# A change to a kernel

A Trainium2 kernel in Tile. Each change is traced through the code before it is run; then its result is given, and at the end why.

## The inputs

From the reference program:

~~~python
D_MODEL = 1024
BATCH = 1
SEQ = 256
DEPTH = 1
MOBA_HEAD_DIM = 64
MOBA_HEADS = (D_MODEL // 2) // MOBA_HEAD_DIM
MOBA_WIDTH = MOBA_HEADS * MOBA_HEAD_DIM
MOBA_BLOCK = 256
MOBA_TOPK = 3
Q_BLOCK = 128
GLA_HEADS = 4
GLA_VAL_DIM = (D_MODEL // 2) // GLA_HEADS
GLA_KEY_DIM = GLA_VAL_DIM // 2
GLA_VWIDTH = GLA_HEADS * GLA_VAL_DIM
GLA_KWIDTH = GLA_HEADS * GLA_KEY_DIM
GLA_GATE_RANK = 16
GLA_GATE_TAU = 16.0
GLA_CHUNK = 64
MIX_WIDTH = MOBA_WIDTH + GLA_VWIDTH
IN_COLS = 3 * MOBA_WIDTH + 2 * GLA_KWIDTH + 2 * GLA_VWIDTH + GLA_GATE_RANK
D_FF = 256 * ((8 * D_MODEL // 3 + 255) // 256)
CONV_WIDTH = 3
ROPE_THETA = 10000.0
EPS = 1e-6
kernel_name = "hymba_moba_gla_convglu"
_drawn_inputs = setup_inputs
def setup_inputs(seed: int = 0) -> dict:
    key = jax.random.key(seed)
    ks = jax.random.split(key, 16)
    f32 = jnp.float32
    D, L = D_MODEL, DEPTH
    nrm = lambda k, shape, fan: jax.random.normal(k, shape, f32) * (fan ** -0.5)
    return {
        "x": jax.random.normal(ks[0], (BATCH, SEQ, D), f32),
        "attn_norm_g": 1.0 + 0.02 * jax.random.normal(ks[1], (L, D), f32),
        "w_in": nrm(ks[2], (L, D, IN_COLS), D),
        "w_gate_up": nrm(ks[3], (L, GLA_GATE_RANK, GLA_KWIDTH), GLA_GATE_RANK),
        "b_gate": 0.1 * jax.random.normal(ks[4], (L, GLA_KWIDTH), f32),
        "gla_norm_g": 1.0 + 0.02 * jax.random.normal(ks[5], (L, GLA_HEADS, GLA_VAL_DIM), f32),
        "w_out": nrm(ks[6], (L, MIX_WIDTH, D), MIX_WIDTH),
        "ffn_norm_g": 1.0 + 0.02 * jax.random.normal(ks[7], (L, D), f32),
        "w_ffn_up": nrm(ks[8], (L, D, 2 * D_FF), D),
        "conv_w": nrm(ks[9], (L, CONV_WIDTH, 2 * D_FF), CONV_WIDTH),
        "conv_b": 0.02 * jax.random.normal(ks[10], (L, 2 * D_FF), f32),
        "w_ffn_down": nrm(ks[11], (L, D_FF, D), D_FF),
        "final_norm_g": 1.0 + 0.02 * jax.random.normal(ks[12], (D,), f32),
    }
def setup_inputs(seed=0):
    import zlib
    import numpy as np
    out = dict(_drawn_inputs(seed))
    spreads = {}
    factors = {'attn_norm_g': 2.83,
     'b_gate': 3.184,
     'gla_norm_g': 6.462,
     'ffn_norm_g': 4.105,
     'conv_b': 4.192,
     'final_norm_g': 2.892}
    for name, (base, spread) in spreads.items():
        noise = np.random.default_rng([zlib.crc32(name.encode()), seed]).standard_normal(out[name].shape)
        drawn = base * np.exp(spread * noise) if base else spread * noise
        out[name] = __import__('jax').numpy.asarray(drawn.astype(out[name].dtype))
    for name, factor in factors.items():
        out[name] = (out[name] * factor).astype(out[name].dtype)
    return out
~~~

## The kernel

This version passes the check below.

~~~python
from contextlib import ExitStack
import numpy as np
import concourse.bass as bass
import concourse.tile as tile
from concourse import mybir
from concourse._compat import with_exitstack
F32 = mybir.dt.float32
F32R = mybir.dt.float32r
I32 = mybir.dt.int32
AF = mybir.ActivationFunctionType
ALU = mybir.AluOpType
D = 1024
S = 256
KT = 8
HM, HD = 8, 64
HG, DK, DV = 4, 64, 128
RANK = 16
WARM = 7
TAU = 16.0
DFF = 2816
NP = DFF // 128
EPS = 1e-6
NG = 256 + RANK + 256
LEVELS = [1, 2, 4, 8, 16, 32]
P_FG, P_BG, P_CW, P_CB = 0, 8, 10, 10 + 3 * 2 * NP
NPAR = P_CB + 2 * NP
@with_exitstack
def trunk_kernel(ctx: ExitStack, tc: tile.TileContext, xT_d, wG_d, w5_d, wo_d, up_d, dn_d,
                 par_d, gla_g_d, fin_g_d, wgu_d, cos_d, sin_d, causal_d, lvl_d, ident_d, out_d):
    nc = tc.nc
    V, A, T, DMA = nc.vector, nc.scalar, nc.tensor, nc.sync
    ctx.enter_context(tc.manual_schedule(engines={mybir.EngineType.PE}))
    const = ctx.enter_context(tc.tile_pool(name="const", bufs=1))
    ring = ctx.enter_context(tc.tile_pool(name="ring", bufs=1))
    main = ctx.enter_context(tc.tile_pool(name="main", bufs=1))
    ps_acc = ctx.enter_context(tc.tile_pool(name="ps_acc", bufs=4, space=bass.MemoryType.PSUM))
    ps_att = ctx.enter_context(tc.tile_pool(name="ps_att", bufs=4, space=bass.MemoryType.PSUM))
    def acc():
        return ps_acc.tile([128, 512], F32, name="acc")
    def att():
        return ps_att.tile([128, 512], F32, name="att")
    A.preload_act_table_set("natural_log_exp_and_others")
    par = const.tile([128, NPAR], F32, name="par")
    cos = const.tile([128, S], F32, name="cos")
    sin = const.tile([128, S], F32, name="sin")
    causal = const.tile([128, 256], F32, name="causal")
    lvl = const.tile([128, len(LEVELS), 32], F32, name="lvl")
    ident = const.tile([128, 128], F32, name="ident")
    id64 = const.tile([128, 64], F32, name="id64")
    wgu = const.tile([RANK, 256], F32, name="wgu")
    ones = const.tile([128, 128], F32, name="ones")
    eps = const.tile([128, 1], F32, name="eps")
    nc.gpsimd.memset(ones, 1.0)
    nc.gpsimd.memset(eps, EPS)
    warm = const.tile([128, 128], F32, name="warm")
    V.memset(warm, 0.0)
    wp = att()
    def warming(n, w):
        for _ in range(n):
            T.matmul(wp[:, :w], warm, warm[:, :w], start=True, stop=True)
    warming(WARM, 128)
    RAW, SPL = 4, 3
    class Slot:
        def __init__(self, src, n, pieces=1):
            self.src, self.n, self.piece = src, n, n // pieces
        def load(self):
            self.raw = ring.tile([128, 2048], F32, name="raw", bufs=RAW)
            for a in range(0, self.n, self.piece):
                DMA.dma_start(self.raw[:, a:a + self.piece], self.src[:, a:a + self.piece])
        def alloc(self):
            self.hi = ring.tile([128, 2048], F32R, name="hi", bufs=SPL)
            self.lo = ring.tile([128, 2048], F32R, name="lo", bufs=SPL)
        def split_hi(self, a, b):
            A.activation(self.hi[:, a:b], self.raw[:, a:b], AF.Copy)
        def split_lo(self, a, b):
            V.tensor_sub(self.lo[:, a:b], self.raw[:, a:b], self.hi[:, a:b])
            if b == self.n:
                load_next()
        def split(self, a, b):
            self.split_hi(a, b)
            self.split_lo(a, b)
        def view(self, w):
            k = self.n // w
            return (self.hi[:, :self.n].rearrange("p (k w) -> p k w", k=k),
                    self.lo[:, :self.n].rearrange("p (k w) -> p k w", k=k))
    def mm3(out, sh, sl, mh, ml, first, last, **kw):
        T.matmul(out, sh, mh, start=first, stop=False, **kw)
        T.matmul(out, sh, ml, start=False, stop=False, **kw)
        T.matmul(out, sl, mh, start=False, stop=last, **kw)
    steps = [(0, 0), (0, 1), (1, 0), (1, 1)] + [(0, k) for k in range(2, 8)] + [(1, k) for k in range(2, 8)]
    steps += [(g, k) for g in range(2, 6) for k in range(8)]
    slots = []
    for n in range(4):
        slots.append(Slot(wG_d[:, 2 * n:2 * n + 2, :].rearrange("p k w -> p (k w)"), 2 * NG))
        if n in (0, 3):
            slots.append(Slot(w5_d[0, 0][:, 1024 * (n // 3):1024 * (n // 3) + 1024], 1024, 1 + (n == 0)))
    for g in range(5):
        for h in range(g == 0, 2):
            slots.append(Slot(w5_d[g, h], 2048, 2 if g == 0 else 1))
    where = {}
    for k in range(KT):
        where[0, k] = (0, 2, 3, 4)[k // 2], k % 2
        where[1, k] = ((1, k), (5, k - 2), (6, k - 4))[min(k // 2, 2)]
        for g in range(2, 6):
            where[g, k] = 7 + 2 * (g - 2) + k // 4, k % 4
    for kh in range(2):
        for jg in range(2):
            slots.append(Slot(wo_d[kh, jg], 2048))
    ups = []
    for i in range(NP):
        ups.append(Slot(up_d[i], 2048))
    items = slots + ups
    nload = [0]
    def load_next():
        if nload[0] < len(items):
            items[nload[0]].load()
            nload[0] += 1
    xg = main.tile([128, KT + KT * S], F32, name="xg")
    pag = xg[:, :KT]
    xT = xg[:, KT:].rearrange("p (k t) -> p k t", k=KT)
    ah = main.tile([128, KT, S], F32R, name="ah", tag="ah")
    al = main.tile([128, KT, S], F32R, name="al", tag="al")
    xsqs = main.tile([128, KT, S], F32, name="xsqs", tag="mh")
    ml = main.tile([128, KT, S], F32R, name="ml")
    rsx = main.tile([128, 8], F32, name="rsx")
    slots[0].raw = ring.tile([128, 2048], F32, name="raw", bufs=RAW)
    def load_x(k0, k1):
        a, b = (KT + S * k0 if k0 else 0), KT + S * k1
        DMA.dma_start(xg[:, a:b], xT_d[:, a:b])
    load_x(0, 1)
    for a, b in ((0, 272), (272, NG), (NG, 2 * NG)):
        DMA.dma_start(slots[0].raw[:, a:b], slots[0].src[:, a:b])
        if b == NG:
            load_x(1, 2)
    nload[0] = 1
    load_next()
    load_x(2, 4)
    load_next()
    load_x(4, 8)
    load_next()
    def xsplit(k):
        A.activation(ah[:, k], xT[:, k], AF.Copy, scale=pag[:, k:k + 1])
        V.scalar_tensor_tensor(al[:, k], xT[:, k], pag[:, k:k + 1], ah[:, k],
                               op0=ALU.mult, op1=ALU.subtract)
    def rsqrt_t(r, ss, n, tmp):
        v, t = tmp
        V.tensor_scalar(v, ss, 1.0 / n, EPS, op0=ALU.mult, op1=ALU.add)
        A.activation(t, ss, AF.Ln, scale=1.0 / n, bias=eps)
        A.activation(r, t, AF.Exp, scale=-0.5)
        V.tensor_mul(t, r, r)
        V.scalar_tensor_tensor(t, t, -0.5, v, op0=ALU.mult, op1=ALU.mult)
        V.scalar_tensor_tensor(r, t, 1.5, r, op0=ALU.add, op1=ALU.mult)
    def rsqrt(r, ss, n, tmp):
        v, t = tmp
        V.tensor_scalar(v, ss, 1.0 / n, EPS, op0=ALU.mult, op1=ALU.add)
        V.tensor_scalar(t.bitcast(I32), v.bitcast(I32), 1, None, op0=ALU.logical_shift_right)
        yield
        V.tensor_scalar(r.bitcast(I32), t.bitcast(I32), -1.0, float(0x5F3759DF),
                        op0=ALU.mult, op1=ALU.add)
        for _ in range(3):
            V.tensor_mul(t, r, r)
            yield
            V.scalar_tensor_tensor(t, t, -0.5, v, op0=ALU.mult, op1=ALU.mult)
            V.scalar_tensor_tensor(r, t, 1.5, r, op0=ALU.add, op1=ALU.mult)
    ap_ = ctx.enter_context(ExitStack())
    at = ap_.enter_context(tc.tile_pool(name="attn", bufs=1))
    gqk = at.tile([128, 2, NG], F32, name="gqk")
    gqT = at.tile([128, 2, S], F32, name="gqT")
    gkT = at.tile([128, 2, S], F32, name="gkT")
    gk1 = at.tile([128, 2, S], F32, name="gk1")
    q1 = at.tile([128, 256], F32, name="q1")
    dec = [at.tile([128, 512 >> i], F32, name=f"dec{i}") for i in range(7)]
    q128 = at.tile([128, 2, 64], F32, name="q128")
    k128 = at.tile([128, 2, 64], F32, name="k128")
    ATd = at.tile([128, 8, 64], F32, name="ATd")
    AT = at.tile([128, 8, 128], F32, name="ATf")
    AT01 = at.tile([128, 4, 128], F32, name="AT01")
    wgs = at.tile([128, 256], F32R, name="wgs")
    lrs = at.tile([128, 2, 8, RANK], F32R, name="lrs")
    lrT = at.tile([128, S], F32R, name="lrT")
    nc.gpsimd.memset(AT[64:128, :, 0:64], 0.0)
    nc.gpsimd.memset(wgs.bitcast(F32), 0.0)
    nc.gpsimd.memset(lrs.bitcast(F32), 0.0)
    mqT = at.tile([128, 4, S], F32, name="mqT")
    mkT = at.tile([128, 4, S], F32, name="mkT")
    mv = at.tile([128, 2, 512], F32, name="mv")
    gv = at.tile([128, 2, 512], F32, name="gv")
    gr = at.tile([128, 2, 512], F32, name="gr")
    glag = at.tile([128, 512], F32, name="glag")
    sm = at.tile([128, 64], F32, name="sm")
    def rstd(tt):
        return rsx[:, tt:tt + 1]
    st = {}
    HALVES = (slice(0, 64), slice(64, 128))
    def xsq(n):
        A.activation(xsqs[:, 2 * n:2 * n + 2], xT[:, 2 * n:2 * n + 2], AF.Square)
    def xadd(n):
        V.tensor_add(xsqs[:, 0:2], xsqs[:, 0:2], xsqs[:, 2 * n:2 * n + 2])
    def xsum():
        s1 = at.tile([128, S], F32, name="s1")
        V.tensor_add(s1, xsqs[:, 0], xsqs[:, 1])
        st["s1"] = s1
        st["mh"] = main.tile([128, KT, S], F32R, name="mh", tag="mh")
    def xnorm():
        p = att()
        for tt in range(2):
            T.matmul(p[:, tt:tt + 1], st["s1"][:, tt * 128:(tt + 1) * 128], ones[:, 0:1],
                     start=True, stop=True)
        rsqrt_t(rsx[:, 0:2], p[:, 0:2], D, (rsx[:, 4:6], rsx[:, 6:8]))
    def xrow():
        p = att()
        for tt in range(2):
            T.matmul(p[:, tt * 128:(tt + 1) * 128], rstd(tt).to_broadcast([128, 128]), ident,
                     start=True, stop=True)
        for t in (cos, sin):
            V.tensor_mul(t, t, p[:, :S])
    def g_evac(tt):
        a, b = st["G"][tt]
        A.activation(gqk[:, tt, 0:272], a[:, :272], AF.Copy, scale=rstd(tt))
        A.activation(gqk[:, tt, 272:528], b[:, :256], AF.Copy, scale=rstd(tt))
    def g_wgs():
        for i in range(2):
            A.activation(wgs[32 * i:32 * i + RANK], wgu, AF.Copy)
        for i in range(2, 4):
            V.tensor_sub(wgs[32 * i:32 * i + RANK], wgu, wgs[0:RANK])
    def g_lr_split():
        lr = gqk[:, :, None, 256:272].to_broadcast([128, 2, 2, RANK])
        l4 = lrs.rearrange("p a (n two z) r -> p a n two z r", two=2, z=2)[:, :, :, :, 0]
        V.tensor_copy(l4[:, :, :, 0], lr)
        V.tensor_sub(l4[:, :, :, 1], lr, l4[:, :, :, 0])
    def g_transpose_lr():
        p = att()
        for tt in range(2):
            T.transpose(p[:, tt * 128:(tt + 1) * 128], lrs[:, tt].rearrange("p n r -> p (n r)").bitcast(F32), ident)
        A.activation(lrT, p[:, :S], AF.Copy)
    def g_transpose(which):
        p = att()
        o, dst, sc = ((0, gqT, DK ** -0.5), (272, gkT, 1.0))[which]
        for pr in range(2):
            for tt in range(2):
                c = pr * S + tt * 128
                T.transpose(p[:, c:c + 128], gqk[:, tt, o + pr * 128:o + (pr + 1) * 128], ident)
        A.activation(dst.rearrange("p a t -> p (a t)"), p, AF.Copy, scale=sc)
        if which:
            A.activation(gk1.rearrange("p a t -> p (a t)"), p, AF.Copy)
    def g_diag():
        dgp = at.tile([128, 2, 256], F32, name="e", bufs=2)
        V.scalar_tensor_tensor(dgp, gqk[:, :, 0:256], DK ** -0.5, gqk[:, :, 272:528],
                               op0=ALU.mult, op1=ALU.mult)
        V.tensor_add(id64, ident[:, 0:64], ident[:, 64:128])
        dg = at.tile([128, 2, 2, 2], F32, name="dg")
        for tt in range(2):
            V.tensor_reduce(dg[:, :, tt, :], dgp[:, tt].rearrange("p (a h d) -> p a h d", a=2, h=2),
                            axis=mybir.AxisListType.X, op=ALU.add)
        st["dg"] = dg.rearrange("p a b c -> p (a b c)")
    def g_diag2(i0):
        for i in range(i0, i0 + 4):
            A.activation(ATd[:, i], id64, AF.Copy, scale=st["dg"][:, i:i + 1])
    def g_gate_mm():
        st["z"] = [att()[:, :S] for _ in range(2)]
        for pr in range(2):
            T.matmul(st["z"][pr], wgs[:, pr * 128:(pr + 1) * 128], lrT, start=True, stop=True)
    def g_gate():
        z = st["z"]
        e = at.tile([128, 512], F32, name="e", bufs=2)
        mn = at.tile([128, 512], F32, name="d")
        for pr in range(2):
            b = par[:, P_BG + pr:P_BG + pr + 1]
            A.activation(e[:, pr * S:(pr + 1) * S], z[pr], AF.Abs, bias=b)
            V.tensor_scalar(mn[:, pr * S:(pr + 1) * S], z[pr], b, 0.0, op0=ALU.add, op1=ALU.min)
        A.activation(e, e, AF.Exp, scale=-1.0)
        A.activation(e, e, AF.Ln, bias=1.0)
        st["mn"], st["ln"] = mn, e
    def g_decay():
        V.tensor_sub(st["mn"], st["mn"], st["ln"])
        A.activation(dec[0], st["mn"], AF.Exp, scale=1.0 / TAU)
    gqf = gqT.rearrange("p a t -> p (a t)")
    gkf = gkT.rearrange("p a t -> p (a t)")
    def two(x, b):
        return x.rearrange("p (n two b) -> p n two b", two=2, b=b)
    def lvl_u(l):
        b = LEVELS[l]
        if l == 0:
            V.tensor_mul(q1, two(gqf, 1)[:, :, 1, 0], two(dec[0], 1)[:, :, 1, 0])
            V.tensor_mul(two(gqf, 1)[:, :, 0, 0], two(gqf, 1)[:, :, 0, 0], two(dec[0], 1)[:, :, 0, 0])
            return
        c = b // 2
        dc = two(dec[l - 1], 1)
        n = 512 // b
        q = q1.rearrange("p (n c) -> p n c", c=1) if l == 1 else two(gqf, c)[:, :, 1]
        V.tensor_mul(two(gqf, c)[:, :, 1], q, dc[:, :, 0].to_broadcast([128, n, c]))
        V.tensor_mul(two(gkf, c)[:, :, 0], two(gkf, c)[:, :, 0], dc[:, :, 1].to_broadcast([128, n, c]))
        V.tensor_mul(dec[l], dc[:, :, 0, 0], dc[:, :, 1, 0])
    def lvl_u64():
        c = 32
        dc = two(dec[5], 1)
        V.tensor_mul(two(gqf, c)[:, :, 1], two(gqf, c)[:, :, 1], dc[:, :, 0].to_broadcast([128, 8, c]))
        V.tensor_mul(two(gkf, c)[:, :, 0], two(gkf, c)[:, :, 0], dc[:, :, 1].to_broadcast([128, 8, c]))
        V.tensor_mul(dec[6], dc[:, :, 0, 0], dc[:, :, 1, 0])
        d6 = dec[6].rearrange("p (a b c) -> p a b c", a=2, b=2)
        V.tensor_mul(q128, gqT[:, :, 192:256], d6[:, :, 1, 0:1].to_broadcast([128, 2, 64]))
        V.tensor_mul(k128, gkT[:, :, 0:64], d6[:, :, 0, 1:2].to_broadcast([128, 2, 64]))
    def lvl_c(l, p, c):
        b = LEVELS[l]
        for g in range(4):
            for j in range(2):
                for h in range(2):
                    ps = slice(64 * h, 64 * h + 64)
                    a = g * 128 + 64 * j
                    q = q1[ps, a // 2:a // 2 + 32] if l == 0 else two(gqf[ps, a:a + 64], b)[:, :, 1]
                    k = gk1.rearrange("p a t -> p (a t)") if l == 0 else gkf
                    T.matmul(p[h][64 * j:64 * j + 64, c + 32 * g:c + 32 * g + 32], k[ps, a:a + 64], q,
                             start=True, stop=True)
        st["lv", l] = (p, c)
    def lvl_d_(l):
        b = LEVELS[l]
        p, c = st["lv", l]
        n = 32 // b
        for h in range(2):
            o = ATd.rearrange("p (g h) (n two b) -> p g h n two b", h=2, two=2, b=b)[:, :, h, :, 1, :]
            m = lvl[:, l].bitcast(I32).rearrange("p (n b) -> p n b", b=b)[:, None].to_broadcast([128, 4, n, b])
            V.copy_predicated(o, m, p[h][:, c:c + 128].rearrange("p (g n b) -> p g n b", g=4, b=b))
    def lvl_first():
        p = [att() for _ in range(2)]
        for l in range(2):
            lvl_c(l, p, 128 * l)
    def lvl_join():
        A.activation(AT[64:128, :, 64:128], ATd[64:128], AF.Copy)
        A.activation(AT[0:64, :, 0:64], ATd[0:64], AF.Copy)
    def lvl_last():
        p = [att() for _ in range(2)]
        for g in range(4):
            for h in range(2):
                ps = slice(64 * h, 64 * h + 64)
                T.matmul(p[h][0:64, g * 64:(g + 1) * 64], gkf[ps, g * 128:g * 128 + 64],
                         gqf[ps, g * 128 + 64:(g + 1) * 128], start=True, stop=True)
        for pr in range(2):
            for t, q in enumerate((gqT[:, pr, 128:192], q128[:, pr])):
                for j, k in enumerate((k128[:, pr], gkT[:, pr, 64:128])):
                    for h in range(2):
                        ps = slice(64 * h, 64 * h + 64)
                        c = 256 + pr * 128 + 64 * t
                        T.matmul(p[h][64 * j:64 * j + 64, c:c + 64], k[ps], q[ps], start=True, stop=True)
        st["last"] = p
    def lvl_last_d():
        for h in range(2):
            p = st["last"][h]
            A.activation(AT.rearrange("p (g h) t -> p g h t", h=2)[0:64, :, h, 64:128],
                         p[0:64, 0:256].rearrange("p (g t) -> p g t", g=4), AF.Copy)
            A.activation(AT01.rearrange("p (a h) t -> p a h t", h=2)[:, :, h],
                         p[:, 256:512].rearrange("p (a t) -> p a t", a=2), AF.Copy)
    def gv_evac(tt):
        A.activation(gv[:, tt], st["gv"][tt], AF.Copy, scale=rstd(tt))
    def gr_evac(tt):
        A.activation(gr[:, tt], st["r"][tt], AF.Silu, scale=rstd(tt))
    def g_av(tt):
        p = att()
        for h in range(HG):
            pr, hh = divmod(h, 2)
            o = p[:, h * DV:(h + 1) * DV]
            vs = slice(h * DV, (h + 1) * DV)
            if tt == 1:
                T.matmul(o, AT01[:, pr * 2 + hh], gv[:, 0, vs], start=True, stop=False)
            i = (pr * 2 + tt) * 2 + hh
            T.matmul(o, AT[:, i], gv[:, tt, vs], start=(tt == 0), stop=True)
        st["o", tt] = p
    def g_norm(tt):
        p = st["o", tt]
        c = 16 * tt
        jk = at.tile([128, 512], F32, name="e", bufs=2)
        for h in range(HG):
            A.activation(jk[:, h * DV:(h + 1) * DV], p[:, h * DV:(h + 1) * DV], AF.Square,
                         accum_out=sm[:, c + h:c + h + 1])
        rsqrt_t(sm[:, c + 4:c + 8], sm[:, c:c + 4], DV, (sm[:, c + 8:c + 12], sm[:, c + 12:c + 16]))
        y = at.tile([128, 512], F32, name="y", bufs=2)
        for h in range(HG):
            hs = slice(h * DV, (h + 1) * DV)
            V.scalar_tensor_tensor(y[:, hs], p[:, hs], sm[:, c + 4 + h:c + 5 + h], glag[:, hs],
                                   op0=ALU.mult, op1=ALU.mult)
        st["y", tt] = y
    def g_tail():
        for tt in range(2):
            g_norm(tt)
        for tt in range(2):
            gr_evac(tt)
            g_gated(tt)
    def g_gated(tt):
        y = st["y", tt]
        V.tensor_mul(y, y, gr[:, tt])
    def g_out():
        p = [att() for _ in range(2)]
        for tt in range(2):
            for h in range(HG):
                for r, rs in enumerate(HALVES):
                    c = 64 * (HG * tt + h)
                    T.transpose(p[r][:, c:c + 64], st["y", tt][rs, h * 128:(h + 1) * 128], ident[rs, rs])
        for r, rs in enumerate(HALVES):
            pv = p[r].rearrange("p (a h t) -> p a h t", a=2, h=HG)
            hi, lo = (x[:, 4:8].rearrange("p h (a t) -> p a h t", a=2)[:, :, :, rs] for x in (st["mh"], ml))
            A.activation(hi, pv, AF.Copy)
            V.tensor_sub(lo, pv, hi)
    def rope_a(which, n):
        qs = at.tile([128, 512], F32, name="qs", bufs=2)
        for i in range(4):
            a, b = 32 * i, 32 * (i ^ 1)
            A.activation(qs[a:a + 32], st["qk"[which]][n][b:b + 32], AF.Copy)
        st["rope", which, n] = qs.rearrange("p (a t) -> p a t", a=2)
    def rope_b(which, n):
        qs = st["rope", which, n]
        o = (mqT, mkT)[which][:, 2 * n:2 * n + 2]
        p = st["qk"[which]][n].rearrange("p (a t) -> p a t", a=2)
        V.tensor_tensor(o, p, cos[:, None, :].to_broadcast([128, 2, S]), op=ALU.mult)
        V.tensor_tensor(qs, qs, sin[:, None, :].to_broadcast([128, 2, S]), op=ALU.mult)
        V.tensor_add(o, o, qs)
    def mv_evac(tt):
        A.activation(mv[:, tt], st["v"][tt], AF.Copy, scale=rstd(tt))
    def m_scores(pr):
        p = [att() for _ in range(2)]
        lvl_c(pr + 2, p, 384)
        for c0, c1 in ((0, 128), (128, 384)):
            for j in range(2):
                for hh in range(2):
                    ps = slice(64 * hh, 64 * hh + 64)
                    a = c0 + 64 * j
                    T.matmul(p[hh][64 * j:64 * j + 64, c0:c1], mqT[ps, pr, a:a + 64], mkT[ps, pr, 0:c1 - c0],
                             start=True, stop=True)
        for hh in range(2):
            st["s", 2 * pr + hh] = p[hh]
    def m_max(h):
        p = st["s", h]
        mx = at.tile([128, 8], F32, name="mx", bufs=4)
        for i, (a, b) in enumerate(((0, 128), (128, 384))):
            V.tensor_tensor_reduce(p[:, a:b], p[:, a:b], causal[:, 256 - (b - a):], -(HD ** -0.5), 3e38,
                                   ALU.add, ALU.min, mx[:, i:i + 1])
        st["mx", h] = mx
    def m_exp(h):
        p, mx = st["s", h], st["mx", h]
        pe = at.tile([128, 384], F32, name="pe", bufs=4)
        for i, (a, b) in enumerate(((0, 128), (128, 384))):
            A.activation(pe[:, a:b], p[:, a:b], AF.Exp, bias=mx[:, i:i + 1], scale=-1.0,
                         accum_out=mx[:, 4 + i:5 + i])
        st["pe", h] = pe
    def m_div(h):
        mx, pe = st["mx", h], st["pe", h]
        V.reciprocal(mx[:, 6:8], mx[:, 4:6])
        A.activation(pe[:, 0:128], pe[:, 0:128], AF.Copy, scale=mx[:, 6:7])
        V.tensor_scalar(pe[:, 128:384], pe[:, 128:384], mx[:, 7:8], None, op0=ALU.mult)
    def m_pt(pr):
        p = [att() for _ in range(2)]
        for h in range(2):
            for c in range(3):
                for r, rs in enumerate(HALVES):
                    T.transpose(p[r][:, (3 * h + c) * 64:(3 * h + c) * 64 + 64],
                                st["pe", 2 * pr + h][rs, c * 128:(c + 1) * 128], ident[rs, rs])
        pt = at.tile([128, 2, 384], F32, name="pt", bufs=3)
        for r, rs in enumerate(HALVES):
            A.activation(pt.rearrange("p h (c t) -> p (h c) t", c=3)[:, :, rs],
                         p[r][:, :384].rearrange("p (n t) -> p n t", n=6), AF.Copy)
        st["pt", pr] = pt
    def m_av(n):
        p = att()
        for pr in (2 * n, 2 * n + 1):
            c = S * (pr % 2)
            for hh in range(2):
                h = 2 * pr + hh
                pt = st["pt", pr][:, hh]
                r = slice(64 * hh, 64 * hh + 64)
                vs = slice(64 * h, 64 * h + 64)
                T.matmul(p[r, c:c + S], mv[:, 0, vs], pt[:, 0:256], start=True, stop=False, skip_group_check=True)
                T.matmul(p[r, c + 128:c + 256], mv[:, 1, vs], pt[:, 256:384],
                         start=False, stop=True, skip_group_check=True)
        mh = st["mh"]
        pv = p.rearrange("p (a t) -> p a t", a=2)
        A.activation(mh[:, 2 * n:2 * n + 2], pv, AF.Copy)
        V.tensor_sub(ml[:, 2 * n:2 * n + 2], pv, mh[:, 2 * n:2 * n + 2])
    plan = {}
    def on(q, f, *a):
        plan.setdefault(q, []).append((f, a))
    def hi(n, *ps):
        for p in ps:
            if p == 0:
                slots[n].alloc()
            slots[n].split_hi(1024 * p, 1024 * p + 1024)
    def lo(n, *ps):
        for p in ps:
            slots[n].split_lo(1024 * p, 1024 * p + 1024)
    def do(*fs):
        for f, *a in fs:
            f(*a)
    for q, f in (
            (2, lambda: do((xsplit, 6), (xsplit, 7), (xsq, 3), (galloc, 6), (ghi, 6), (glo, 6), (ghi, 7), (glo, 7))),
            (4, lambda: do((xadd, 3), (xsum,), (hi, 5, 0), (lo, 5, 0), (hi, 6, 0))),
            (9.5, lambda: do((xnorm,), (lo, 6, 0))),
            (10, lambda: do((g_evac, 0), (g_evac, 1), (g_lr_split,), (hi, 6, 1), (lo, 6, 1))),
            (10.5, lambda: do((DMA.dma_start, lvl, lvl_d), (DMA.dma_start, causal, causal_d))),
            (11, lambda: do((xrow,), (g_wgs,), (hi, 7, 0))),
            (12.5, lambda: do((g_transpose_lr,), (g_transpose, 0), (g_transpose, 1), (lo, 7, 0), (g_diag,))),
            (13.5, lambda: do((g_gate_mm,), (g_gate,), (hi, 7, 1), (g_decay,), (lo, 7, 1), (hi, 8, 0))),
            (14.5, lambda: do((lvl_u, 0), (lo, 8, 0), (hi, 8, 1), (lvl_u, 1), (lo, 8, 1))),
            (16, lambda: do((rope_a, 0, 0), (rope_b, 0, 0), (rope_a, 0, 1), (rope_b, 0, 1), (hi, 9, 0), (lo, 9, 0), (hi, 9, 1), (lo, 9, 1))),
            (20, lambda: do((hi, 10, 0), (lo, 10, 0), (hi, 10, 1), (DMA.dma_start, glag, gla_g_d))),
            (24, lambda: do((lvl_first,), (lvl_u, 2), (rope_a, 1, 0), (rope_b, 1, 0), (rope_a, 1, 1), (rope_b, 1, 1), (lo, 10, 1), (hi, 11, 0), (lo, 11, 0), (g_diag2, 0), (g_diag2, 4))),
            (28.5, lambda: do((hi, 11, 1), (m_scores, 0), (m_max, 0), (m_exp, 0), (m_max, 1), (m_exp, 1), (lvl_u, 3), (m_div, 0), (m_div, 1), (lo, 11, 1), (lvl_d_, 2), (lvl_d_, 0), (lvl_d_, 1), (hi, 12, 0), (lo, 12, 0))),
            (32, lambda: do((hi, 12, 1), (m_scores, 1), (m_pt, 0), (m_max, 2), (m_exp, 2), (m_max, 3), (m_exp, 3), (lvl_u, 4), (m_div, 2), (m_div, 3), (lo, 12, 1), (lvl_d_, 3), (mv_evac, 0), (mv_evac, 1), (hi, 13, 0), (lo, 13, 0))),
            (35.5, lambda: do((hi, 13, 1), (m_scores, 2), (m_pt, 1), (m_max, 4), (m_exp, 4), (m_max, 5), (m_exp, 5), (lvl_u, 5), (m_div, 4), (m_div, 5), (lo, 13, 1), (lvl_d_, 4))),
            (36.5, lambda: do((hi, 14, 0), (lo, 14, 0))),
            (39, lambda: do((hi, 14, 1), (m_scores, 3), (m_pt, 2), (m_max, 6), (m_exp, 6), (m_max, 7), (m_exp, 7), (lvl_u64,), (lvl_d_, 5), (m_div, 6), (m_div, 7), (lvl_join,), (lo, 14, 1))),
            (40, lambda: do((gv_evac, 0), (gv_evac, 1), (hi, 15, 0), (lo, 15, 0))),
            (42, lambda: do((lvl_last,), (m_av, 0), (lvl_last_d,), (hi, 15, 1), (lo, 15, 1))),
            (43.5, lambda: do((m_pt, 3),)),
            (44, lambda: do((hi, 16, 0), (lo, 16, 0), (hi, 16, 1), (lo, 16, 1))),
            (45, lambda: do((m_av, 1),)),
            (46, lambda: do((g_av, 0), (g_av, 1))),
            (48, lambda: do((g_tail,), (hi, 17, 0), (lo, 17, 0), (hi, 17, 1), (lo, 17, 1))),
            (51, lambda: do((g_out,),)),
            (52, lambda: do((hi, 18, 0), (lo, 18, 0), (hi, 18, 1), (lo, 18, 1)))):
        on(q, f)
    ctx.enter_context(tc.manual_schedule(engines={mybir.EngineType.Activation, mybir.EngineType.DVE}))
    def galloc(k):
        if k % 2 == 0:
            slots[where[0, k][0]].alloc()
    def ghi(k):
        slots[where[0, k][0]].split_hi(NG * (k % 2), NG * (k % 2) + NG)
    def glo(k):
        slots[where[0, k][0]].split_lo(NG * (k % 2), NG * (k % 2) + NG)
    slots[0].alloc()
    V.tensor_copy(slots[0].hi[:, :272], slots[0].raw[:, :272])
    xsplit(0)
    slots[0].split_hi(272, NG)
    slots[0].split_lo(0, 272)
    slots[0].split_lo(272, NG)
    xsplit(1)
    ghi(1)
    glo(1)
    slots[1].alloc()
    slots[1].split(0, 512)
    xsq(0)
    slots[1].split(512, 1024)
    for dst, src in ((ident, ident_d), (cos, cos_d), (sin, sin_d), (par, par_d), (wgu, wgu_d)):
        DMA.dma_start(dst, src)
    for k in (2, 4):
        xsplit(k)
        xsplit(k + 1)
        xsq(k // 2)
        galloc(k)
        ghi(k)
        glo(k)
        ghi(k + 1)
        glo(k + 1)
        xadd(k // 2)
    def emit(q):
        for f, a in plan.get(q, []):
            f(*a)
    names = ["G", "q", "k", "v", "gv", "r"]
    for q, (g, k) in enumerate(steps):
        emit(q)
        if k == 0:
            if g == 0:
                st["G"] = [(acc(), att()) for _ in range(2)]
            else:
                st[names[g]] = [acc() for _ in range(2)]
        n, kk = where[g, k]
        h_, l_ = slots[n].view(512 if g else NG)
        if g in (1, 2):
            for pr in range(4):
                if pr == 2:
                    emit(q + 0.5)
                cs = slice(pr * 128, pr * 128 + 128)
                mm3(st[names[g]][pr // 2][:, (pr % 2) * S:(pr % 2 + 1) * S], h_[:, kk, cs], l_[:, kk, cs],
                    ah[:, k], al[:, k], k == 0 and pr % 2 == 0, k == KT - 1, skip_group_check=True)
            continue
        if g == 0:
            for i, (mov, sta) in enumerate(((h_, ah), (h_, al), (l_, ah))):
                if i == 1:
                    emit(q + 0.5)
                for c, (c0, c1) in enumerate(((0, 272), (272, 528))):
                    for tt in range(2):
                        T.matmul(st["G"][tt][c][:, :c1 - c0], sta[:, k, tt * 128:(tt + 1) * 128],
                                 mov[:, kk, c0:c1], start=k == 0 and i == 0, stop=k == KT - 1 and i == 2)
            continue
        for tt in range(2):
            if tt:
                emit(q + 0.5)
            sh = ah[:, k, tt * 128:(tt + 1) * 128]
            sl = al[:, k, tt * 128:(tt + 1) * 128]
            mm3(st[names[g]][tt], sh, sl, h_[:, kk], l_[:, kk], k == 0, k == KT - 1)
    hh_ = main.tile([128, KT, S], F32R, name="hh", tag="ah")
    hl_ = main.tile([128, KT, S], F32R, name="hl", tag="al")
    wacc = [acc() for _ in range(4)]
    sq = {}
    for q in range(48, 64):
        ph, j = divmod(q - 48, 8)
        emit(q)
        if q == 56:
            ctx.enter_context(tc.manual_schedule())
        o = wacc[j % 4][:, (j // 4) * S:(j // 4 + 1) * S]
        h_, l_ = slots[15 + 2 * ph + j // 4].view(512)
        cs = slice((j % 4) * 128, (j % 4 + 1) * 128)
        for kk in range(4):
            if kk == 2:
                emit(q + 0.5)
            k = 4 * ph + kk
            mm3(o, h_[:, kk, cs], l_[:, kk, cs], st["mh"][:, k], ml[:, k],
                ph == 0 and kk == 0 and j < 4, ph == 1 and kk == 3, skip_group_check=True)
        if ph == 1:
            if j == 0:
                ap_.close()
                ff = ctx.enter_context(tc.tile_pool(name="ffn", bufs=1, reuse_waits="tile"))
                sqs = ff.tile([128, KT, S], F32, name="sqs", tag="big")
            if j % 4 == 0:
                ups[j // 4].alloc()
            hT = xT
            piece = (j % 4 * 512, j % 4 * 512 + 512) if j < 6 else None
            if piece:
                ups[j // 4].split_hi(*piece)
            V.tensor_add(hT[:, j], o, xT[:, j])
            A.activation(hh_[:, j], hT[:, j], AF.Copy, scale=par[:, P_FG + j:P_FG + j + 1])
            if piece:
                ups[j // 4].split_lo(*piece)
            V.scalar_tensor_tensor(hl_[:, j], hT[:, j], par[:, P_FG + j:P_FG + j + 1], hh_[:, j],
                                   op0=ALU.mult, op1=ALU.subtract)
            A.activation(sqs[:, j], hT[:, j], AF.Square)
    downs = {}
    def dload(i):
        d = ff.tile([128, D], F32, name="draw", bufs=3)
        DMA.dma_start(d, dn_d[i])
        downs[i] = [d]
    def dhi(i):
        hi = ff.tile([128, D], F32R, name="dhi", bufs=4)
        lo = ff.tile([128, D], F32R, name="dlo", bufs=4)
        A.activation(hi, downs[i][0], AF.Copy)
        downs[i] += [hi, lo]
    def dlo(i):
        d, hi, lo = downs[i]
        V.tensor_sub(lo, d, hi)
    finb = ff.tile([128, D], F32, name="finb")
    rb = ff.tile([128, S], F32, name="rb")
    us = [ff.tile([128, 2, S + 2], F32, name=f"us{i}") for i in range(3)]
    for u in us:
        nc.gpsimd.memset(u[:, :, 0:2], 0.0)
    def ffn_stat_a():
        p = acc()
        for tt in range(2):
            T.matmul(p[:, tt:tt + 1], s1[:, tt * 128:(tt + 1) * 128], ones[:, 0:1], start=True, stop=True)
        rs = ff.tile([128, 8], F32, name="rs")
        st["rs"] = rs
        return rsqrt(rs[:, 0:2], p[:, 0:2], D, (rs[:, 2:4], rs[:, 4:6]))
    def ffn_stat_c():
        rs = st["rs"]
        p2 = acc()
        for tt in range(2):
            T.matmul(p2[:, tt * 128:(tt + 1) * 128], rs[:, tt:tt + 1].to_broadcast([128, 128]), ident,
                     start=True, stop=True)
        A.activation(rb, p2[:, :S], AF.Copy)
    upo, cv, gg = {}, {}, {}
    SPLIT_BANKS = (0, NP - 1)
    def up_alloc(i):
        if i in SPLIT_BANKS:
            upo[i] = [att()[:, :S], att()[:, :S]]
        else:
            p = att()
            upo[i] = [p[:, :S], p[:, S:], p]
    def up_mm(i, half, ks):
        h_, l_ = ups[i].view(256)
        cs = slice(half * 128, half * 128 + 128)
        for k in ks:
            mm3(upo[i][half], h_[:, k, cs], l_[:, k, cs], hh_[:, k], hl_[:, k], k == 0, k == KT - 1)
    def conv_u(i, a):
        u = us[i % 3]
        if a is None:
            V.tensor_tensor(u[:, :, 2:], upo[i][2].rearrange("p (a t) -> p a t", a=2),
                            rb[:, None, :].to_broadcast([128, 2, S]), op=ALU.mult)
        else:
            V.tensor_mul(u[:, a, 2:], upo[i][a], rb)
    def conv_a(i, a):
        u = us[i % 3]
        if i not in cv:
            cv[i] = ff.tile([128, 2, S], F32, name="c", bufs=3)
        m = a * NP + i
        A.activation(cv[i][:, a], u[:, a, 2:], AF.Identity, bias=par[:, P_CB + m:P_CB + m + 1],
                     scale=par[:, P_CW + 2 * 2 * NP + m:P_CW + 2 * 2 * NP + m + 1])
    def conv_b(i, a):
        c, u = cv[i], us[i % 3]
        m = a * NP + i
        for w in (1, 0):
            wc = P_CW + w * 2 * NP + m
            V.scalar_tensor_tensor(c[:, a], u[:, a, w:w + S], par[:, wc:wc + 1], c[:, a],
                                   op0=ALU.mult, op1=ALU.add)
        if a == 0:
            A.activation(c[:, 0], c[:, 0], AF.Silu)
    def gate_hi(i):
        c = cv[i]
        V.tensor_mul(c[:, 0], c[:, 0], c[:, 1])
        gh = ff.tile([128, S], F32R, name="gh", bufs=4)
        gl = ff.tile([128, S], F32R, name="gl", bufs=4)
        A.activation(gh, c[:, 0], AF.Copy)
        gg[i] = (gh, gl)
    def gate_lo(i):
        gh, gl = gg[i]
        V.tensor_sub(gl, cv[i][:, 0], gh)
    HK = (KT, KT - 2)
    BANKS = (2, 3)
    dacc = {}
    def part(x, tt, n):
        k = HK[tt] * 128
        if n == 2:
            return x[:, k:]
        return x[:, :k].rearrange("p (k a j) -> p a k j", a=2, j=64)[:, n]
    def bank(tt, n):
        return dacc[tt, n] if n == 2 else dacc[tt, n].rearrange("p (k j) -> p k j", j=64)
    def down_mm(i, tt, n):
        gh, gl = gg[i]
        _, hi, lo = downs[i]
        ts = slice(tt * 128, (tt + 1) * 128)
        mm3(bank(tt, n), gh[:, ts], gl[:, ts], part(hi, tt, n), part(lo, tt, n), False, i == NP - 1,
            skip_group_check=True)
    def residuals():
        for tt in range(2):
            k = HK[tt]
            for n in range(BANKS[tt]):
                dacc[tt, n] = (acc() if n < 2 else att())[:, :64 * k if n < 2 else D - 128 * k]
        for k in range(HK[1], KT):
            c = 128 * (k - HK[1])
            T.matmul(dacc[1, 2][:, c:c + 128], hT[:, k, 128:256], ident, is_transpose=True,
                     start=c == 0, stop=False, skip_group_check=True)
        for tt in range(2):
            for k in range(HK[tt]):
                for n, rs in enumerate(HALVES):
                    T.matmul(dacc[tt, n][:, 64 * k:64 * k + 64], hT[rs, k, tt * 128:(tt + 1) * 128],
                             ident[rs, rs], is_transpose=True, start=k == 0, stop=False, skip_group_check=True)
    DOWN = [(tt, n) for tt in range(2) for n in range(BANKS[tt])]
    def hi(n, p):
        if p == 0:
            ups[n].alloc()
        ups[n].split_hi(1024 * p, 1024 * p + 1024)
    def lo(n, p):
        ups[n].split_lo(1024 * p, 1024 * p + 1024)
    def conv_bb(i):
        conv_b(i, 0)
        conv_b(i, 1)
    def ids(i):
        conv_a(i, 0)
        conv_a(i, 1)
    up_alloc(0)
    for ks in (range(KT - 1), (KT - 1,)):
        for half in range(2):
            up_mm(0, half, ks)
    dload(0)
    ups[1].split_hi(1024, 2048)
    hi(2, 0)
    ups[1].split_lo(1024, 2048)
    s1 = ff.tile([128, S], F32, name="s1")
    V.tensor_reduce(s1, sqs.rearrange("p k t -> p t k"), axis=mybir.AxisListType.X, op=ALU.add)
    hi(2, 1)
    lo(2, 0)
    lo(2, 1)
    dload(1)
    DMA.dma_start(finb, fin_g_d)
    up_alloc(1)
    up_mm(1, 0, range(KT))
    steps = ffn_stat_a()
    up_mm(1, 1, range(KT))
    hi(3, 0)
    hi(3, 1)
    for n, _ in enumerate(steps):
        if n < 4:
            ups[3].split_lo(512 * n, 512 * n + 512)
    dload(2)
    up_alloc(2)
    up_mm(2, 0, range(KT))
    hi(4, 0)
    lo(4, 0)
    hi(4, 1)
    ffn_stat_c()
    up_mm(2, 1, range(KT))
    lo(4, 1)
    conv_u(0, 0)
    conv_u(0, 1)
    ids(0)
    dhi(0)
    conv_u(1, None)
    conv_bb(0)
    ids(1)
    gate_hi(0)
    dlo(0)
    gate_lo(0)
    dload(3)
    up_alloc(3)
    up_mm(3, 0, range(KT))
    up_mm(3, 1, range(KT))
    residuals()
    hi(5, 0)
    conv_bb(1)
    conv_u(2, None)
    ids(2)
    lo(5, 0)
    hi(5, 1)
    gate_hi(1)
    dhi(1)
    conv_bb(2)
    gate_lo(1)
    gate_hi(2)
    dhi(2)
    lo(5, 1)
    gate_lo(2)
    dlo(1)
    dlo(2)
    for i in range(4, NP):
        if i < NP - 1:
            dload(i)
        nxt = i + 2 < NP
        up_alloc(i)
        for half in ((0, 1) if i < NP - 1 else (1, 0)):
            up_mm(i, half, range(KT))
        if i < NP - 1:
            for n in ((0, 1) if i == 4 else (i - 3,)):
                for d in DOWN:
                    down_mm(n, *d)
        if nxt:
            hi(i + 2, 0)
        conv_u(i - 1, None)
        ids(i - 1)
        if nxt:
            lo(i + 2, 0)
            hi(i + 2, 1)
        conv_bb(i - 1)
        dhi(i - 1 if i < NP - 1 else i)
        gate_hi(i - 1)
        if nxt:
            lo(i + 2, 1)
        if i == NP - 1:
            conv_u(i, 1)
            conv_a(i, 1)
        gate_lo(i - 1)
        if i < NP - 1:
            dlo(i - 1)
        if i == NP - 2:
            dload(NP - 1)
            dhi(i)
            dlo(i)
    n = NP - 1
    conv_b(n, 1)
    dlo(n)
    conv_u(n, 0)
    conv_a(n, 0)
    conv_b(n, 0)
    gate_hi(n)
    gate_lo(n)
    A.preload_act_table_set("abs_reciprocal_sqrt_and_small")
    for i in range(NP - 4, NP - 1):
        down_mm(i, 0, 0)
        down_mm(i, 0, 1)
    down_mm(NP - 4, 1, 0)
    down_mm(n, 0, 0)
    down_mm(n, 0, 1)
    for i in range(NP - 3, NP):
        down_mm(i, 1, 0)
    for p in (1, 2):
        for i in range(NP - 4, NP):
            down_mm(i, 1, p)
    fin = ff.tile([128, 24], F32, name="fin")
    yy = ff.tile([128, 2, D], F32, name="yy", tag="big")
    for tt in range(2):
        y = yy[:, tt]
        c = 12 * tt
        last = BANKS[tt] - 1
        vn, r, t = (fin[:, c + n:c + n + 1] for n in range(3))
        for n in range(BANKS[tt]):
            d = dacc[tt, n]
            ss, v = (fin[:, c + m + 2 * n:c + m + 2 * n + 1] for m in (5, 6))
            jk = ff.tile([128, 512], F32, name="jk")
            A.activation(jk[:, :d.shape[-1]], d, AF.Square, scale=D ** -0.5, accum_out=ss)
            if n == 0:
                V.tensor_scalar(v, ss, EPS, None, op0=ALU.add)
            elif n < last:
                V.tensor_add(v, ss, vb)
            if n < last:
                vb = v
                V.tensor_mul(part(y, tt, n), bank(tt, n), part(finb, tt, n))
        A.activation(r, ss, AF.Abs_reciprocal_sqrt, bias=vb)
        V.tensor_scalar(vn, ss, vb, -0.5, op0=ALU.add, op1=ALU.mult)
        V.scalar_tensor_tensor(t, r, vn, r, op0=ALU.mult, op1=ALU.mult)
        V.scalar_tensor_tensor(r, t, 1.5, r, op0=ALU.add, op1=ALU.mult)
        rows = out_d[tt * 128:(tt + 1) * 128]
        if tt:
            a = 128 * HK[1]
            V.tensor_scalar(y[:, 512:a], y[:, 512:a], r, None, op0=ALU.mult)
            DMA.dma_start(rows[:, 512:a], y[:, 512:a])
            V.scalar_tensor_tensor(y[:, a:], d, r, finb[:, a:], op0=ALU.mult, op1=ALU.mult)
            DMA.dma_start(rows[:, a:], y[:, a:])
            A.activation(y[:, :512], y[:, :512], AF.Copy, scale=r)
            A.dma_start(rows[:, :512], y[:, :512])
        else:
            V.scalar_tensor_tensor(part(y, tt, n), bank(tt, n), r, part(finb, tt, n), op0=ALU.mult, op1=ALU.mult)
            A.activation(part(y, tt, 0), part(y, tt, 0), AF.Copy, scale=r)
            DMA.dma_start(rows, y)
def _layout(inputs):
    a = {k: np.asarray(v) for k, v in inputs.items()}
    x = a["x"][0]
    w = a["w_in"][0]
    f = np.ascontiguousarray
    def ktile(m):
        return m.reshape(-1, 128, m.shape[1]).transpose(1, 0, 2)
    xT = f(np.concatenate([a["attn_norm_g"][0].reshape(8, 128).T,
                           ktile(x.T).reshape(128, KT * S)], axis=1))
    wG = f(ktile(np.concatenate([w[:, 1536:1792], w[:, 3072:3088], w[:, 1792:2048]], axis=1)))
    w5 = np.stack([w[:, c:c + 512].reshape(2, 4, 128, 512).transpose(0, 2, 1, 3).reshape(2, 128, 2048)
                   for c in (0, 512, 1024, 2048, 2560)])
    wo = a["w_out"][0].reshape(2, 4, 128, 2, 512).transpose(0, 3, 2, 1, 4).reshape(2, 2, 128, 2048)
    up = a["w_ffn_up"][0].reshape(8, 128, 2, NP, 128).transpose(3, 1, 0, 2, 4).reshape(NP, 128, 2048)
    dn = a["w_ffn_down"][0].reshape(NP, 128, D)
    cols = [a["ffn_norm_g"][0].reshape(8, 128),
            a["b_gate"][0].reshape(2, 128)]
    cols += [a["conv_w"][0, j].reshape(2 * NP, 128) for j in range(3)]
    cols += [a["conv_b"][0].reshape(2 * NP, 128)]
    par = f(np.concatenate(cols, axis=0).T)
    gla_g = f(np.broadcast_to(a["gla_norm_g"][0].reshape(1, 512), (128, 512)))
    fin_g = f(np.broadcast_to(a["final_norm_g"].reshape(1, D), (128, D)))
    inv = (1.0 / (np.float32(10000.0) ** (np.arange(0, HD, 2, dtype=np.float32) / np.float32(HD)))).astype(np.float32)
    ang = np.arange(S, dtype=np.float32)[:, None] * inv[None, :]
    c32, s32 = np.cos(ang.astype(np.float64)), np.sin(ang.astype(np.float64))
    cos = np.concatenate([c32, c32] * 2, axis=1).T.astype(np.float32)
    sin = np.concatenate([-s32, s32] * 2, axis=1).T.astype(np.float32)
    i = np.arange(128)
    causal = np.where(i[:, None] >= i[None, :], 0.0, -1e30).astype(np.float32)
    causal = np.concatenate([np.zeros_like(causal), causal], axis=1)
    lvl = np.zeros((128, len(LEVELS), 32), np.float32)
    j = np.arange(32)
    for n, b in enumerate(LEVELS):
        lvl[:, n] = (i[:, None] % 64 // b) == (2 * (j // b))[None, :]
    return {"xT": xT, "wG": wG, "w5": f(w5), "wo": f(wo), "up": f(up), "dn": f(dn),
            "par": par, "gla_g": gla_g, "fin_g": fin_g, "wgu": f(a["w_gate_up"][0]),
            "cos": f(cos), "sin": f(sin), "causal": causal, "lvl": lvl,
            "ident": np.eye(128, dtype=np.float32)}
def kernel(**inputs):
    import concourse.bacc as _bacc
    from concourse.bass_utils import run_bass_kernel_spmd as _run
    nc = _bacc.Bacc("TRN2", target_bir_lowering=False, num_devices=1)
    arrays, args = {}, []
    for name, a in _layout(inputs).items():
        arrays[f"in_{name}"] = a
        args.append(nc.dram_tensor(f"in_{name}", a.shape, mybir.dt.from_np(a.dtype),
                                   kind="ExternalInput").ap())
    args.append(nc.dram_tensor("out_y", (S, D), F32, kind="ExternalOutput").ap())
    with tile.TileContext(nc) as tc:
        trunk_kernel(tc, *args)
    r = _run(nc, [arrays], core_ids=[0])
    return r.results[0]["out_y"].reshape(1, S, D)
~~~

## The check

Each version is built for the chip and then run in the instruction-level simulator with its race detector on. The run must end, and the outputs must be finite and agree with the reference within bounds. A version can fail by a data race, a semaphore race, a deadlock, NaN or inf, wrong values, a read of memory that it has not written, or a refusal by the build. The simulator fills memory that was never written with NaN and refuses most reads of bytes that still belong to an earlier tile. Tile gives a tile its slot at its first write; tiles of one tag take their slots in the order in which the code first writes them, while other ready work may be reordered; a deadlock over slots is found when the kernel is built.

## Change 1, to the kernel above

~~~diff
--- before.py
+++ after.py
@@ -211,7 +211,7 @@
         p = att()
         for tt in range(2):
             T.matmul(p[:, tt * 128:(tt + 1) * 128], rstd(tt).to_broadcast([128, 128]), ident,
-                     start=True, stop=True)
+                     is_transpose=True, start=True, stop=True)
         for t in (cos, sin):
             V.tensor_mul(t, t, p[:, :S])
     def g_evac(tt):
@@ -302,6 +302,7 @@
         V.tensor_mul(k128, gkT[:, :, 0:64], d6[:, :, 0, 1:2].to_broadcast([128, 2, 64]))
     def lvl_c(l, p, c):
         b = LEVELS[l]
+        w = 32 if b == 32 else 64
         for g in range(4):
             for j in range(2):
                 for h in range(2):
@@ -309,13 +310,19 @@
                     a = g * 128 + 64 * j
                     q = q1[ps, a // 2:a // 2 + 32] if l == 0 else two(gqf[ps, a:a + 64], b)[:, :, 1]
                     k = gk1.rearrange("p a t -> p (a t)") if l == 0 else gkf
-                    T.matmul(p[h][64 * j:64 * j + 64, c + 32 * g:c + 32 * g + 32], k[ps, a:a + 64], q,
+                    T.matmul(p[h][64 * j:64 * j + w, c + 32 * g:c + 32 * g + 32], k[ps, a:a + w], q,
                              start=True, stop=True)
         st["lv", l] = (p, c)
     def lvl_d_(l):
         b = LEVELS[l]
         p, c = st["lv", l]
         n = 32 // b
+        if n == 1:
+            for h in range(2):
+                for ps in (slice(0, 32), slice(64, 96)):
+                    V.tensor_copy(ATd.rearrange("p (g h) t -> p g h t", h=2)[ps, :, h, 32:64],
+                                  p[h][ps, c:c + 128].rearrange("p (g t) -> p g t", g=4))
+            return
         for h in range(2):
             o = ATd.rearrange("p (g h) (n two b) -> p g h n two b", h=2, two=2, b=b)[:, :, h, :, 1, :]
             m = lvl[:, l].bitcast(I32).rearrange("p (n b) -> p n b", b=b)[:, None].to_broadcast([128, 4, n, b])
@@ -650,7 +657,7 @@
         p2 = acc()
         for tt in range(2):
             T.matmul(p2[:, tt * 128:(tt + 1) * 128], rs[:, tt:tt + 1].to_broadcast([128, 128]), ident,
-                     start=True, stop=True)
+                     is_transpose=True, start=True, stop=True)
         A.activation(rb, p2[:, :S], AF.Copy)
     upo, cv, gg = {}, {}, {}
     SPLIT_BANKS = (0, NP - 1)
@@ -876,6 +883,7 @@
                 V.tensor_add(v, ss, vb)
             if n < last:
                 vb = v
+            if n < last or tt:
                 V.tensor_mul(part(y, tt, n), bank(tt, n), part(finb, tt, n))
         A.activation(r, ss, AF.Abs_reciprocal_sqrt, bias=vb)
         V.tensor_scalar(vn, ss, vb, -0.5, op0=ALU.add, op1=ALU.mult)
@@ -883,13 +891,11 @@
         V.scalar_tensor_tensor(r, t, 1.5, r, op0=ALU.add, op1=ALU.mult)
         rows = out_d[tt * 128:(tt + 1) * 128]
         if tt:
-            a = 128 * HK[1]
-            V.tensor_scalar(y[:, 512:a], y[:, 512:a], r, None, op0=ALU.mult)
-            DMA.dma_start(rows[:, 512:a], y[:, 512:a])
-            V.scalar_tensor_tensor(y[:, a:], d, r, finb[:, a:], op0=ALU.mult, op1=ALU.mult)
+            a = 480
+            V.tensor_scalar(y[:, a:], y[:, a:], r, None, op0=ALU.mult)
             DMA.dma_start(rows[:, a:], y[:, a:])
-            A.activation(y[:, :512], y[:, :512], AF.Copy, scale=r)
-            A.dma_start(rows[:, :512], y[:, :512])
+            A.activation(y[:, :a], y[:, :a], AF.Copy, scale=r)
+            A.dma_start(rows[:, :a], y[:, :a])
         else:
             V.scalar_tensor_tensor(part(y, tt, n), bank(tt, n), r, part(finb, tt, n), op0=ALU.mult, op1=ALU.mult)
             A.activation(part(y, tt, 0), part(y, tt, 0), AF.Copy, scale=r)
~~~

### Trace

1. The hunks, in order.
- `xrow`: the two broadcast matmuls into one `att()` bank gain `is_transpose=True`; operands `rstd(tt)` broadcast to [128,128] and `ident`.
- `lvl_c`: for `b == 32` (level 5) the stationary operand and the output shrink from 64 to `w = 32`: PSUM partitions 64j..64j+32.
- `lvl_d_`: for `n == 1` (level 5) four `V.tensor_copy` replace two `copy_predicated`; they read `p[h]` and write `ATd`.
- `ffn_stat_c`: the same `is_transpose=True` on the matmuls into `p2`, an `acc()` bank.
- Final norm: the multiply by `finb` now also runs for tt=1, n=2; it writes `yy` (tag `big`).
- Final store for tt=1: two pieces cut at column 480, in place of three.

2. `xrow`, values. Before: `out = lhsT.T @ ident` with `lhsT[k, m] = rstd[k]`, so `out[m, n] = rstd[n]`. A transpose of the same operand gives `out[m, n] = in[n, m] = rstd[n]`. The same row appears on every partition. The Trainium skill (TensorE: Matmul & The Clock Gate) describes a transpose as a matmul of the data against the identity, `in.T @ identity`, which is this operand order. `rsx`, `ident` and `p` are all F32, so the output dtype equals the input dtype. `ident` is 128 by 128 and matches the 128 input partitions.

3. `xrow`, written-bits. tt=0 writes columns 0:128 with `start=True`; tt=1 writes 128:256 with `start=True`. Does the second start harm the first block? The Trainium skill (PSUM — Partial Sum Buffer) states that a first matmul clears the bits of the bank, not the data. Nothing adds to columns 0:128 later; `V.tensor_mul(t, t, p[:, :S])` reads 0:256, all written. The pairing rule for narrow transposes concerns 1- and 2-byte elements, and these are 4-byte.

4. `xrow`, legality of the operand. The stationary operand has free step 0, an access pattern unchanged by the diff. Is a step-0 source refused in transpose mode? The Trainium skill does not say, and the builder's checks are not printed. It remains a risk, with no line that shows a refusal. The neighbours on TensorE are the step-10 and step-11 `mm3` calls into `acc` banks, a different pool, so their accumulation bits are untouched.

5. `ffn_stat_c`. `rs[:, tt:tt + 1]` is the result `r` of `rsqrt`, F32; the loop `for n, _ in enumerate(steps)` drains the generator before `ffn_stat_c()`. Columns 0:128 and 128:256 of `p2` are written and `A.activation(rb, p2[:, :S], AF.Copy)` reads exactly these. The argument of steps 2 and 3 carries over, and so does the open risk of step 4.

6. `lvl_c`, which call changes? `LEVELS[5] = 32`. `lvl_first` runs l=0,1; `m_scores(pr)` runs `lvl_c(pr + 2, p, 384)`, so only pr=3 (plan point 39) has w=32. Trips:
- g=0, j=0: a=0, `k[ps, 0:32]`, output partitions 0:32, columns 384:416.
- g=0, j=1: a=64, `k[ps, 64:96]`, partitions 64:96.
- g=2, j=1: a=320, keys 320:352, columns 448:480.
- g=3, j=1: a=448, keys 448:480, columns 480:512.
`q = two(gqf[ps, a:a + 64], 32)[:, :, 1]` is [64,1,32], unchanged. K=64, M=32, N=32: the output has 32 partitions, equal to the stationary's 32 columns, and starts at 0 or 64. Row tile h=0 writes bank `p[0]` and h=1 writes `p[1]`, so two row tiles never share a bank.

7. Unwritten PSUM. Partitions 32:64 and 96:128, columns 384:512, of both banks now stay unwritten. Who reads them? The score matmuls write columns 0:128 and 128:384 on partitions 0:64 and 64:128, each with `start=True`, so none accumulates on stale bits. `m_max` and `m_exp` read `(0, 128), (128, 384)` only. The new `lvl_d_(5)` reads `p[h][ps, c:c + 128]` for `slice(0, 32), slice(64, 96)`, the written quadrants exactly. No other reader of `st["lv", 5]` exists.

8. `lvl_d_(5)`, same elements as the mask? The mask is `(i % 64 // b) == 2 * (j // b)`. With b=32 and j<32 the right side is 0, so it is true for i%64<32: partitions 0:32 and 64:96, all columns. The old destination with n=1 was `[:, :, h, :, 1, :]`, columns 32:64 of slot (g,h). The new one is `[ps, :, h, 32:64]`, shape [32,4,32], and the source `p (g t) -> p g t` with g=4 is [32,4,32]. The copied set is identical. The other partitions keep zeros from `g_diag2`, which writes all eight `ATd[:, i]` at point 24, so `lvl_join` reads written bytes.

9. `lvl_d_(5)`, engine rules and order. Each copy has one PSUM input and an SBUF F32 output starting on the same partition, 0 or 64. On VectorE it follows `lvl_u64` (which touches `gqf`, `gkf`, `dec`) and precedes `m_div(6)`. ScalarE's `m_exp(6)` and `m_exp(7)` read the same banks; Tile serializes two engines on one bank within a tile. The removed `copy_predicated` had a dependency on `lvl`, which the copy no longer reads; its dependencies on the matmuls and on `ATd` come back through the copies' own operands.

10. Final multiply. The `vb = v` line stays under `if n < last`. For tt=0, `last = 1`: the multiply runs for n=0 only, as before, and the `else` branch handles n=1. For tt=1, `last = 2`: it runs for n=0,1,2. With `HK[1] = 6`, k=768. n=0 and n=1 cover `y[:, :768]` in interleaved 64-column pieces. n=2 has `part(y, 1, 2) = y[:, 768:]`, 256 columns; `bank(1, 2)` is `att()[:, :D - 128 * 6]`, 256 columns; `part(finb, 1, 2)` is `finb[:, 768:]`. Shapes agree. The ScalarE `Square` on the same bank is ordered against it by Tile's bank tracking, as in step 9.

11. Final scale and stores, tt=1. All 1024 columns of `y` hold `dacc * finb` before scaling. VectorE scales 480:1024 by `r` (544 columns) and ScalarE scales 0:480; each column is scaled once. Is `r` final? The last `scalar_tensor_tensor(r, t, 1.5, r, ...)` precedes both in the code, and `ss`, `vb` are as before. The old form was `(d * r) * finb`, the new `(d * finb) * r`, a rounding difference on 256 columns. The DMAs write `rows[:, 480:]` and `rows[:, :480]`, disjoint and complete; byte offset 1920 is a multiple of 4. The removed block held the last read of `dacc[1, 2]`; the new multiply takes over that read. No tile, tag or slot is added.

12. Weighing. No fault follows from the printed lines. The riskiest new access is the level-5 read of a partly written PSUM bank, closed by `for ps in (slice(0, 32), slice(64, 96))`, which matches `64 * j:64 * j + w`. The remaining doubt is a build refusal of the step-0 operand in transpose mode (step 4), which no line shows. The version is expected to pass.

Verdict before the run: it passes the check (chance of passing: 80 in 100).

### Result

The version passed the check. It also gave the right result on a Trainium2 chip.

## Why change 1 passed

A near version read memory that it had not written, or went out of bounds:

~~~text
RuntimeError: Attempt to read data for psum tensor att_1023 (id: 33) accessed memory that's potentially conflicting with
  - att_829 (line 41, id: 23)
~~~

From that version to this one:

~~~diff
--- before.py
+++ after.py
@@ -318,4 +318,10 @@
         p, c = st["lv", l]
         n = 32 // b
+        if n == 1:
+            for h in range(2):
+                for ps in (slice(0, 32), slice(64, 96)):
+                    V.tensor_copy(ATd.rearrange("p (g h) t -> p g h t", h=2)[ps, :, h, 32:64],
+                                  p[h][ps, c:c + 128].rearrange("p (g t) -> p g t", g=4))
+            return
         for h in range(2):
             o = ATd.rearrange("p (g h) (n two b) -> p g h n two b", h=2, two=2, b=b)[:, :, h, :, 1, :]
@@ -876,6 +882,7 @@
             elif n < last:
                 V.tensor_add(v, ss, vb)
+            if n < last:
+                vb = v
             if n < last or tt:
-                vb = v if n < last else vb
                 V.tensor_mul(part(y, tt, n), bank(tt, n), part(finb, tt, n))
         A.activation(r, ss, AF.Abs_reciprocal_sqrt, bias=vb)
~~~

The exposed place is the level-5 read of the score banks. With `w = 32 if b == 32 else 64`, `lvl_c` writes `p[h][64 * j:64 * j + w, ...]`, which is partitions 0:32 and 64:96 of columns 384:512. Partitions 32:64 and 96:128 of those columns are never written under the new tile. The branch `if n == 1` reads `p[h][ps, c:c + 128]` for `slice(0, 32), slice(64, 96)` only, then returns.

The near version lacked that branch, so level 5 fell through to `V.copy_predicated(o, m, p[h][:, c:c + 128]...)`, whose source names all 128 partitions. The mask was false on the unwritten partitions, but the access pattern still covered them. The message fits: a read of `att_1023` met bytes of the earlier tile `att_829`. It does not name the instruction. The other hunk between the two versions gives `vb` the same values in every trip, so the added branch is the only difference that changes what is read, and with it the refusal was gone. The deciding rule is the simulator's, stated in the check: most reads of bytes that still belong to an earlier tile are refused, this `copy_predicated` among them.

The same `copy_predicated` line stands in the passing kernel for levels 0 to 4, where `w` is 64 and j=0,1 write all 128 partitions. On a chip the false mask would likely have discarded the stale values (not run).

The trace in hindsight. One sentence of step 8 is false, without harm to the verdict: in columns 32:64 the partitions 32:64 and 96:128 do not keep zeros. They hold the diagonal that `g_diag2` writes from `id64` and the entries that levels 0 to 4 copy there. The old mask and the new slices both leave them as they are. Steps 7 and 8 decided it: they listed the unwritten quadrants, 32:64 and 96:128 of columns 384:512, matched the new slices to `64 * j:64 * j + w`, and showed that the mask at b=32 selects the same partitions. Steps 4 and 5 rested on builder checks that are not printed and left them open. The result settles that doubt: the build accepted the step-0 operand with `is_transpose=True`, and the separate chip run gave the right result. The trace named no fault.

To carry over. When a change shrinks the partitions that a matmul writes into a recycled PSUM tile, list every reader's access pattern against the written partitions and columns. In the near version the predicated copy counted as reading its whole source pattern, masked partitions included.
